# A change to a kernel

A Trainium2 kernel in raw Bass. Each change is traced through the code before it is run; then its result is given, and at the end why.

## The inputs

From the reference program:

~~~python
D_MODEL = 1024
BATCH = 1
SEQ = 256
DEPTH = 1
HEAD_DIM = 64
MOBA_HEADS = 8
DSA_HEADS = 8
N_HEADS = MOBA_HEADS + DSA_HEADS
MIX_WIDTH = N_HEADS * HEAD_DIM
MOBA_WIDTH = MOBA_HEADS * HEAD_DIM
DSA_WIDTH = DSA_HEADS * HEAD_DIM
MOBA_BLOCK = 256
MOBA_TOPK = 3
IDX_HEADS = 4
IDX_DIM = 64
DSA_TOPK_MAX = 256
N_BUCKETS = 32
MAX_DISTANCE = 4096
PEER_HEADS = 8
PEER_NKEYS = 128
PEER_EXPERTS = PEER_NKEYS * PEER_NKEYS
PEER_DKEY = 256
PEER_TOPK = 16
Q_CHUNK = 128
T_CHUNK = 128
EPS = 1e-6
PROJ_SIZES = (MOBA_WIDTH, MOBA_WIDTH, MOBA_WIDTH, DSA_WIDTH, DSA_WIDTH, DSA_WIDTH,
              IDX_HEADS * IDX_DIM, IDX_DIM, IDX_HEADS)
PROJ_WIDTH = 3 * MOBA_WIDTH + 3 * DSA_WIDTH + IDX_HEADS * IDX_DIM + IDX_DIM + IDX_HEADS
DEPTH_2 = 2
N_MIXERS = 2
ROPE_THETA = 10000.0
NORM_EPS = 1e-6
Q_BLOCK = 128
NSA_Q_HEADS = D_MODEL // HEAD_DIM
NSA_KV_HEADS = 4
NSA_GROUP = NSA_Q_HEADS // NSA_KV_HEADS
CMP_BLOCK = 32
CMP_STRIDE = 16
CMP_HIDDEN = 4 * HEAD_DIM
SEL_BLOCK = 64
def setup_inputs(seed=0):
    out = dict(first_inputs(seed))
    for name, value in second_inputs(seed + 1).items():
        if name != "x":
            out[name + "_2"] = value
    return out
def setup_inputs(seed=0):
    import zlib
    import numpy as np
    out = dict(_drawn_inputs(seed))
    spreads = {}
    factors = {'norm_attn': 7.068,
     'norm_ffn': 6.368,
     'norm_final': 7.559,
     'nsa_phi_b1_2': 44.17,
     'nsa_phi_b2_2': 41.144,
     'swa_sinks_2': 12.721,
     'ada_b_2': 3.611,
     'norm_g_2': 2.931,
     'nsa_cmp_pe_2': 4.271}
    for name, (base, spread) in spreads.items():
        noise = np.random.default_rng([zlib.crc32(name.encode()), seed]).standard_normal(out[name].shape)
        drawn = base * np.exp(spread * noise) if base else spread * noise
        out[name] = __import__('jax').numpy.asarray(drawn.astype(out[name].dtype))
    for name, factor in factors.items():
        out[name] = (out[name] * factor).astype(out[name].dtype)
    return out
~~~

## The kernel

This version passes the check below. Parts that the changes do not touch are left out, as marked.

~~~python
from contextlib import ExitStack
import numpy as np
import concourse.bass as bass
from concourse import mybir
F32 = mybir.dt.float32
F32R = mybir.dt.float32r
BF16 = mybir.dt.bfloat16
I32 = mybir.dt.int32
U32 = mybir.dt.uint32
ALU = mybir.AluOpType
ACT = mybir.ActivationFunctionType
AX = mybir.AxisListType.X
P = 128
D = 1024
DB = D // P
T = 256
TT = T // P
HD = 64
# ... lines 19 to 21 left out
SLOTS = 8
# ... lines 23 to 25 left out
HIGHS = 4
PEER_HEADS, NKEYS, TOPK = 8, 128, 16
DSA_TOPK = T // 4
N_CMP = (T - 32) // 16 + 1
# ... lines 30 to 65 left out
def shape_constants():
# ... lines 67 to 91 left out
    first = [16, 23, 32, 46, 64, 91, 128, 182]
# ... lines 93 to 125 left out
A_VALS = 24064
A_IDXF = 23808
# ... lines 128 to 132 left out
A_Q = 2560
# ... lines 134 to 140 left out
A_HID = 11520
A_KCC = 11776
A_VCC = 11840
A_GATE = 12096
A_T1, A_T2 = 19456, 19712
A_SPARE = 19968
A_SQ = 24576
A_WG = 26624
# ... lines 149 to 155 stand in the diff
A_NF = 27648
A_HIDDEN = 8192
A_HIDDEN_LOW = 9216
HIDS = 4
# ... lines 160 to 163 left out
ADA_BEFORE = dict(start=0, qk1=2 * DB, mixer1=3 * DB, out1=4 * DB, peer=5 * DB, layer2=6 * DB, mixer2=12 * DB, mlp2=14 * DB)
def two_blocks(nc, a):
    ctx = ExitStack()
    with ctx:
        def sb(name, shape, dt=F32):
            return ctx.enter_context(nc.sbuf_tensor(name, shape, dt))
# ... lines 170 to 173 left out
        S = Sem()
# ... lines 175 to 180 left out
        def at(name, where, shape, dt=F32, offset=0):
# ... lines 182 to 186 left out
        ring = at("ring", "ring", [P, SLOTS, D])
# ... lines 188 to 198 left out
        ident_b = sb("ident_b", [P, P], BF16)
        mask_b = sb("mask_b", [P, 2, T], BF16)
        cmp_b = sb("cmp_b", [P, 2, 16], BF16)
        small = sb("small", [P, 64])
        cvec = sb("cvec", [P, 2, DB])
        csilu = sb("csilu", [P, 2, DB])
        ada_b = sb("ada_b", [P, ADA_VECS, DB])
        norms = sb("norms", [P, 10, DB])
        mod = sb("mod", [P, ADA_VECS, DB])
        scl = sb("scl", [P, 6, DB])
        gate = sb("gate", [P, 4, DB])
        iw = sb("iw", [P, 2, 4])
        negmax = sb("negmax", [P, 2, 4])
        sums = sb("sums", [P, 2, 4])
# ... lines 213 to 218 stand in the diff
        bias_rows = nc.dram_tensor("bias_rows", (16, ROW_COLS), F32, kind="Internal")
        ident = const[:, C_IDENT:C_IDENT + P]
        ones = const[:, C_ONES:C_ONES + 16]
        iota = const[:, C_IOTA:C_IOTA + P]
        iota16 = const[:, C_IOTA:C_IOTA + 16]
        def A(first, *shape):
            n = int(np.prod(shape))
            v = arena[:, first:first + n]
            if len(shape) == 2:
                return v.rearrange("p (a b) -> p a b", a=shape[0])
            if len(shape) == 3:
                return v.rearrange("p (a b c) -> p a b c", a=shape[0], b=shape[1])
            if len(shape) == 4:
                return v.rearrange("p (a b c d) -> p a b c d", a=shape[0], b=shape[1], c=shape[2])
            return v
# ... lines 234 to 251 left out
        def y_wait(engine, n, t):
            if t == 0:
                engine.wait_ge(S["y_half"], n + 1)
            else:
                engine.wait_ge(S["chunk_used"], LAST_OF_Y[n] + 1)
# ... lines 257 to 269 left out
        Q2 = A(A_Q, DB, T)
        RAW = A(A_RAW, 3, T)
        KD = A(A_KD, 8, T)
        KC, VC = A(A_KC, 2, T), A(A_VC, 2, T)
        Z = A(A_Z, 2, 4, T)
# ... lines 275 to 280 stand in the diff
        RELU = A(A_RELU, 2, T)
        WG = A(A_WG, DB, 48)
        GATE = A(A_GATE, 2, 48)
        def rel(t, h):
            if t == 0:
                return banks[:, 5 - h % 2, (h % 2) * T + (h // 2) * P:(h % 2) * T + (h // 2 + 1) * P]
# ... lines 287 to 304 stand in the diff
        chunk = FIRST_CHUNK
        OUTS = {}
        n_out = 0
        for name, n in [("qk1", 18), ("wq", 16), ("u", NKEYS), ("nsa", 16), ("up2", 32), ("swa", 9), ("up3", 32)]:
            OUTS[name] = n_out
# ... lines 310 to 313 left out
        def _(sp):
            sp.dma_start(cvec[:], a["cvec"]).then_inc(S["c_loaded"], 16)
            sp.dma_start(X[:], a["x"].rearrange("a (t p) d -> p (a t) d", p=P)).then_inc(S["x_loaded"], 16)
            def load_chunk(c, more=0):
                s = c % SLOTS
                sp.wait_ge(S["chunk_used"], more + (c - SLOTS + 1))
                src = a["stream"][c] if isinstance(more, int) else a["stream"][bass.ds(more + c, 1)].rearrange("o p n -> (o p) n")
                sp.dma_start(ring[:, s, :], src).then_inc(S[f"slot{s}"], 16)
            def load_ada(i, slots, used, chunk_of_ada, landed, more=0):
                if used is not None:
                    sp.wait_ge(S["ada_used"], more + used)
                src = a["ada"][chunk_of_ada] if isinstance(more, int) else \
                    a["ada"][bass.ds(more + chunk_of_ada, 1)].rearrange("o p n -> (o p) n")
                sp.dma_start(A(slots[i % 2], D), src).then_inc(S[f"{landed}{i % 2}"], 16)
            for c in range(2 * DB):
                if c >= 4:
                    sp.wait_ge(S["ada_used"], c - 3)
                sp.dma_start(A(ADA_START[c % 4], D), a["ada"][c]).then_inc(S[f"ada1_slot{c % 4}"], 16)
            for c in range(SLOTS):
                sp.dma_start(ring[:, c, :], a["stream"][c]).then_inc(S[f"slot{c}"], 16)
# ... lines 334 to 348 left out
            sp.wait_ge(S["xt_ready"], DB // 2)
# ... lines 350 to 354 left out
            start, beside = chunk["v"] + 4, chunk["v"] + 12
            load_chunks(ahead, start)
            sp.wait_ge(S["chunk_used"], chunk["v"])
            sp.wait_ge(S["gates_ready"], GROUPS)
            sp.dma_start(ROPE_POS.bitcast(I32), a["pos"].to_broadcast([P, T])).then_inc(S["pos_loaded"], 16)
            for k in range(DB):
                load_chunk(start + k)
                if k >= 2:
                    sp.wait_ge(S["ada_used"], ADA_BEFORE["peer"] + k - 1)
                sp.dma_start(ada_ring[:, k % 2, :], a["ada"][5 * DB + k]).then_inc(S[f"ada_slot{k % 2}"], 16)
            with sp.Fori(0, 6) as r:
                for s in range(2 * DB):
                    load_chunk(beside + s, r * (2 * DB))
                    if s % 2 == 0:
                        k = s // 2
                        sp.wait_ge(S["ada_used"], r * DB + (ADA_BEFORE["layer2"] + k - 1))
                        sp.dma_start(ada_ring[:, k % 2, :], a["ada"][bass.ds(r * DB + (6 * DB + k), 1)].rearrange("o p n -> (o p) n"))\
                            .then_inc(S[f"ada_slot{k % 2}"], 16)
            ahead = chunk["nsa"]
            load_chunks(beside + 12 * DB, ahead)
            for i in range(SLOTS):
                load_chunk(ahead + i)
                if i == 0:
                    sp.dma_start(A(A_NF, D), a["norm_final"].to_broadcast([P, D])).then_inc(S["nf_loaded"], 16)
                    sp.dma_start(WG, a["wg"]).then_inc(S["wg_loaded"], 16)
                if i == 1:
                    sp.dma_start(A(A_SINK, 16), a["sinks"].to_broadcast([P, 16])).then_inc(S["sink_loaded"], 16)
                    sp.dma_start(A(A_W2, 2, 2, HD), a["w2"]).then_inc(S["phi_loaded"], 16)
                if i == 2:
                    sp.dma_start(A(A_W2D, 2, 2, HD)[:, :, 0, :], a["w2"][:, 0, :, :]).then_inc(S["phi_loaded"], 16)
# ... lines 385 to 391 stand in the diff
                if i == 6:
                    sp.dma_start(A(A_CONST, C_CMP - C_ROPE), a["const"][:, C_ROPE:C_CMP]).then_inc(S["rope_loaded"], 16)
            load_chunks(ahead + SLOTS, chunk["out2"] + SLOTS)
            ahead = chunk["out2"] + SLOTS
            for i in range(2 * DB):
                load_ada(i, ADA_LAYER3, ADA_BEFORE["mixer2"] + i - 1 if i >= 2 else None, 12 * DB + i, "ada3_slot")
            beside = chunk["mlp2"] + SLOTS
            load_chunks(ahead, beside)
            with sp.Fori(0, 4) as r:
                for k in range(DB):
                    load_chunk(beside + 2 * k, r * (2 * DB))
                    load_ada(k, ADA_LAYER3, ADA_BEFORE["mlp2"] + k - 1, 14 * DB + k, "ada_mlp", r * DB)
                    load_chunk(beside + 2 * k + 1, r * (2 * DB))
            load_chunks(beside + 8 * DB, CHUNKS)
            for t in range(TT):
                sp.wait_ge(S["x_ready"], 7 * TT + t + 1 - TT)
                sp.dma_start(a["out"][0, t * P:(t + 1) * P, :], X[:, t, :]).then_inc(S["stored"], 16)
            sp.wait_ge(S["stored"], 16 * TT)
# ... lines 410 to 430 left out
        def _(pe):
            def arrived(c):
                pe.wait_ge(S[f"slot{c % SLOTS}"], 16 * (c // SLOTS + 1))
# ... lines 434 to 439 left out
            def passes(out, w, x, start, stop, **kw):
                (wh, wl), (xh, xl) = w, x
                pe.matmul(out, wh, xh, start=start, stop=False, **kw)
                pe.matmul(out, wh, xl, start=False, stop=False, **kw)
                return pe.matmul(out, wl, xh, start=False, stop=stop, **kw)
            def columns_of(w, lo, n):
                return w[0][:, lo:lo + n], w[1][:, lo:lo + n]
            def chunk_blocks(c, out, rhs, start=True, stop=True, more=0, ready=None, middle=None):
# ... lines 448 to 454 left out
                m.then_inc(S["chunk_used"], 1)
            def out_bank(n, more=None):
                if more is None:
                    if n >= 2:
                        pe.wait_ge(S["out_taken"], n - 1)
                else:
                    pe.wait_ge(S["out_taken"], more + (n - 1))
                return banks[:, 6 + n % 2, 0:T]
            def product(name, n, rhs, chunks_each=1, at=0, out0=0, between=lambda m: None, ready=None):
                for m in range(n):
                    out = out_bank(OUTS[name] + out0 + m)
                    for q in range(chunks_each):
                        chunk_blocks(chunk[name] + at + m * chunks_each + q, out,
                                     lambda k: rhs(q * DB + k), q == 0, q == chunks_each - 1,
                                     ready=ready if m == 0 else None)
# ... lines 470 to 472 left out
            def h_tile(k, t):
                return HTH[:, k, tile[t]], HTL[:, k, tile[t]]
            def norm_transpose(n):
                for t in range(TT):
                    pe.wait_ge(S["xn_ready"], TT * n + t + 1)
                    for b in range(DB):
                        m = pe.transpose(banks[:, b // 2, (b % 2) * T + t * P:(b % 2) * T + (t + 1) * P],
                                         XN[:, t, b * P:(b + 1) * P], ident)
# ... lines 481 to 487 left out
            def ada_columns(accs, call, more=None):
                if call:
                    pe.wait_ge(S["mod_ready"], call if more is None else more + call)
                for i, acc in enumerate(accs):
                    for b in range(DB):
# ... lines 493 to 499 stand in the diff
                        k = c * per + kk
                        if ready:
# ... lines 502 to 508 stand in the diff
                    m.then_inc(S["chunk_used"], 1)
                    for n, after in rows_after:
                        if after == c:
                            broadcast_gate(n)
            def broadcast_gate(n):
# ... lines 514 to 516 left out
                for b in range(DB):
                    m = pe.matmul(banks[:, 4 + b // 4, b % 4 * P:(b % 4 + 1) * P], gate_columns(n)[:, b, :], ident,
                                  start=True, stop=True)
                m.then_inc(S["gate_rows_ready"], 1)
            def scores(s, keys, queries):
                n, t, g, kind = s["n"], s["t"], s["g"], s["kind"]
# ... lines 523 to 528 stand in the diff
                for j in range(4):
                    h = 4 * g + j
                    hp = half[h % 2]
                    pe.matmul(outs[j], queries(s, h)[hp, tile[t]], keys(s, h)[hp, 0:w], start=j < 2, stop=False,
                              skip_group_check=True)
                for j in range(4):
                    o, last = outs[j], outs[j][:, w - P:w] if w >= P else None
                    if kind in ("moba", "dsa"):
                        m = pe.matmul(o, flip, BIAS[:, 4 * g + j, T - w:T], start=False, stop=kind == "moba",
                                      skip_group_check=True)
                    if kind == "dsa":
                        m = pe.matmul(o, ident_b[:], sel_b[:, t, 0:w], start=False, stop=True, skip_group_check=True)
                    if kind in ("sel", "win"):
                        m = pe.matmul(last, ident_b[:], mask_b[:, 0, P:T], start=False, stop=True, skip_group_check=True)
# ... lines 543 to 558 left out
            def values(s, vals):
                n, t, g, w, u = s["n"], s["t"], s["g"], width(s), s["unit"]
                pe.wait_ge(S["pt_taken"], n + 1)
                if s["first"] and u >= 2:
                    pe.wait_ge(S["y_low_ready"], u - 1)
                kts = -(-w // P)
                for jj in range(2):
                    for kt in range(kts):
                        ww = min(P, w - kt * P)
                        for j in (2 * jj, 2 * jj + 1):
                            m = pe.matmul(banks[half[j % 2], 6 + u % 2, (j // 2) * P:(j // 2 + 1) * P],
                                          vals(s, 4 * g + j, kt)[0:ww], PT[0:ww, n % 2, j, kt, :],
# ... lines 571 to 585 stand in the diff
                      start=True, stop=True).then_inc(S["rows_ready"], 1)
            pe.wait_ge(S["const_loaded"], 32)
            norm_transpose(0)
            pe.wait_ge(S["ada_used"], ADA_BEFORE["qk1"])
            ada_columns([ACC1[:, v, :] for v in range(2)], 0)
            pe.wait_ge(S["narrow_split"], 1)
            pe.wait_ge(S["rows_taken"], 1)
            for t in range(TT):
                for k in range(DB):
                    if t == 0:
                        h_ready(0, k)
                    m = passes(banks[:, 4, t * P:t * P + 68], h_tile(k, t), (WIKH[:, k, :], WIKL[:, k, :]),
# ... lines 598 to 605 left out
            pe.wait_ge(S["out_taken"], OUTS["qk1"] + 18)
# ... lines 607 to 629 left out
            pe.wait_ge(S["out_taken"], OUTS["wq"] + 16)
            for t in range(TT):
                for hp in range(16):
# ... lines 633 to 639 left out
                    if t == 1 and hp % 8 == 7:
                        m.then_inc(S["chunk_used"], 1)
# ... lines 642 to 670 left out
            def experts(j, first, last, more=0):
# ... lines 672 to 680 left out
                m.then_inc(S["chunk_used"], 1)
# ... lines 682 to 698 left out
            def rope(units, u0, raw0, more):
                for i, (raw, kind, par) in enumerate(units):
                    u = u0 + i
                    pe.wait_ge(S["out_taken"], raw0 + raw + 1)
# ... lines 703 to 724 left out
            def mlp(name, norm):
# ... lines 726 to 729 left out
                def down(c, j, first=False, last=False, more=0):
# ... lines 731 to 738 left out
                    m.then_inc(S["chunk_used"], 1)
# ... lines 740 to 750 left out
                down(c0 + 63, 31, last=True)
            norm_transpose(2)
            pe.wait_ge(S["rope_loaded"], 16)
            roped_product("nsa", 16, ROPES2, 0, 2)
            for t in range(TT):
                if t == 0:
                    pe.wait_ge(S["narrow_split"], 2)
                for k in range(DB):
# ... lines 759 to 795 stand in the diff
                    return A(A_KCC, 64)[:, g * N_CMP:(g + 1) * N_CMP]
                return KD[:, g + (4 if s["kind"] == "win" else 0), :]
            def vals2(s, h, kt):
                g = s["g"]
                if s["kind"] == "cmp":
# ... lines 801 to 807 stand in the diff
            ada_columns([A(first, D) for first in A_ACC3[:2]], 5)
            mlp("2", 3)
            pe.wait_ge(S["ada_used"], ADA_BEFORE["mlp2"] + 4 * DB)
            ada_columns([A(first, D) for first in A_ACC3[2:]], 6)
# ... lines 812 to 814 left out
            for t in range(TT):
                for k in range(DB):
                    m = passes(banks[:, 4, t * P:(t + 1) * P], h_tile(k, t), columns_of(w, k * P, P), k == 0, k == DB - 1)
            m.then_inc(S["chunk_used"], 1)
            pe.wait_ge(S["rope_done"], ROPE2 + ROPE3)
            pe.wait_ge(S["vv_taken"], 3)
# ... lines 821 to 825 left out
        def _(act):
            def square_sums(n):
                for t in range(TT):
# ... lines 829 to 833 left out
                    act.activation(small[:, 16 + 2 * n + t:17 + 2 * n + t], small[:, 2 * n + t:2 * n + t + 1], ACT.Sqrt,
                                   scale=1.0 / D, bias=epsc[:]).then_inc(S["rms_ready"], 1)
            def load_roots():
                act.activation(small[:, 62:63], epsc[:], ACT.Sqrt)
            def high(c, more=None):
                slot, n = f"slot{c % SLOTS}", 16 * (c // SLOTS + 1)
                act.wait_ge(S[slot], n if more is None else more * 16 + n)
                act.activation(WH[:, c % HIGHS, :], ring[:, c % SLOTS, :], ACT.Copy).then_inc(S["high_ready"], 1)
            def used(c, more=None, between=lambda: None):
                act.wait_ge(S["chunk_used"], c + 1 if more is None else more * SLOTS + (c + 1))
                between()
                if c + HIGHS in NTH_SPLIT:
                    high(c + HIGHS, more)
            def norm(n, k, before_shift=lambda: None):
# ... lines 848 to 852 left out
                def take_high(b):
                    act.wait_ge(S["ht_by_act"], 6 * n + b + 1)
                    act.activation(HTH[:, b, :], HT[:, b, :], ACT.Copy).then_inc(S["hth_by_act"], 1)
                for b in range(6):
                    act.wait_ge(S["xt_ready"], DB // 2 * n + b // 2 + 1)
                    act.activation(HT[:, b, :], banks[:, b // 2, (b % 2) * T:(b % 2 + 1) * T], ACT.Identity,
                                   scale=scl[:, n, b:b + 1], bias=mod[:, v, b:b + 1]).then_inc(S["ht_by_act"], 1)
# ... lines 860 to 862 left out
            def take(name, n, dst, func=ACT.Copy, scale=lambda m: 1.0):
                for m in range(n):
                    used(chunk[name] + m)
                    o = OUTS[name] + m
                    act.activation(dst(m), banks[:, 6 + o % 2, 0:T], func, scale=scale(m)).then_inc(S["out_taken"], 1)
# ... lines 868 to 880 left out
            def take_probs(s):
# ... lines 882 to 886 left out
                act.activation(PT[0:ww, n % 2, :, 0:kts, :],
                               banks[0:ww, 4:6, :].rearrange("p b (j k c) -> p (b j) k c", j=2, k=2)[:, :, 0:kts, :],
                               ACT.Copy).then_inc(S["pt_taken"], 1)
            def take_values(s):
                n, u = s["n"], s["unit"]
                act.wait_ge(S["values_done"], n + 1)
# ... lines 893 to 903 stand in the diff
                        exps(steps[i + 1])
                take_probs(steps[-1])
                for s in steps[-2:]:
                    if s["last"]:
                        take_values(s)
# ... lines 909 to 911 left out
            for dst, src in [(ada_b[:], a["ada_b"]), (norms[:], a["norms"]), (valid[:], a["const"][:, C_VALID:C_VALID + 4])]:
# ... lines 913 to 930 left out
            act.activation(small[:, 42:44], small[:, 40:42], ACT.Sqrt, scale=1.0 / 64, bias=epsc[:]).then_inc(S["ik_rms"], 1)
# ... lines 932 to 936 left out
            act.activation(IKT, banks[:, 4, T:2 * T], ACT.Copy).then_inc(S["ikt_taken"], 1)
# ... lines 938 to 966 left out
            for t in range(TT):
                for q in range(4):
                    if t and q % 2:
                        act.wait_ge(S["chunk_used"], chunk["subkeys"] + q // 2 + 1)
# ... lines 971 to 974 left out
            def experts(first, last):
                c0, o0 = chunk["u"], OUTS["u"]
                def take_gelu(c, o, dst, r):
                    used(c, r)
                    act.activation(dst, banks[:, 6 + o % 2, 0:T], ACT.Gelu).then_inc(S["out_taken"], 1)
# ... lines 980 to 1028 left out
            def gated_high(j, more=0):
                src = GA[:, j, :] if isinstance(more, int) else GA[:, bass.ds(more + j, 1), :].rearrange("p o t -> p (o t)")
                act.activation(ga_parts[:, j % 2, 0, :], src, ACT.Copy).then_inc(S["ga_high_ready"], 1)
# ... lines 1032 to 1034 left out
            act.wait_ge(S["out_taken"], OUTS["u"] + NKEYS)
# ... lines 1036 to 1053 left out
            for m in range(16):
# ... lines 1055 to 1062 left out
                act.activation(dst, banks[:, 6 + o % 2, 0:T], ACT.Copy, scale=scale).then_inc(S["out_taken"], 1)
                if m == 5:
                    act.wait_ge(S["rope_done"], 2)
                    for kv, src in ((0, KC), (1, VC)):
                        if kv:
                            act.wait_ge(S["out_taken"], OUTS["nsa"] + 4)
                        for par in range(2):
                            for shift in range(2):
                                act.dma_start(Z[half[shift], kv, par::2, 0:T - 1], src[half[par], :, shift:shift + T - 1])\
                                    .then_inc(S[f"z_loaded{kv}"], 16)
            act.wait_ge(S["gate_ready"], 1)
            act.activation(GATE, banks[:, 4, 0:T].rearrange("p (t c) -> p t c", t=2)[:, :, 0:48], ACT.Exp, scale=-1.0)\
                .then_inc(S["gate_taken"], 1)
# ... lines 1076 to 1094 stand in the diff
                    at = 48 + 2 * (k % 2) + t
                    act.activation(SQUARES, y_banks(t), ACT.Square, accum_out=small[:, at:at + 1]).then_inc(S["y_sums"], 1)
                    act.wait_ge(S["y_sums"], TT * k + t + 1)
                    act.activation(small[:, at + 4:at + 5], small[:, at:at + 1], ACT.Sqrt, scale=1.0 / D, bias=epsc[:])\
                        .then_inc(S["y_rms"], 1)
            def hidden(name):
                c0, o0, base = chunk["mlp" + name], OUTS["up" + name], 32 * (int(name) - 2)
                def take_relu(c, j, more=None):
                    used(c, more)
# ... lines 1104 to 1107 left out
                    act.activation(RELU[:, j % 2, :], banks[:, 6 + (o0 + j) % 2, 0:T], ACT.Relu).then_inc(S["out_taken"], 1)
# ... lines 1109 to 1128 left out
            for m in range(9):
# ... lines 1130 to 1133 left out
                act.activation(RAW[:, m % 3, :], banks[:, 6 + o % 2, 0:T], ACT.Copy, scale=0.125 if m else 1.0)\
                    .then_inc(S["out_taken"], 1)
            used(chunk["swa"] + 9)
            act.activation(VV[:, :, 0:P], banks[:, 4, 0:T].rearrange("p (t c) -> p t c", t=2), ACT.Copy)\
                .then_inc(S["vv_taken"], 1)
# ... lines 1139 to 1145 left out
        def _(dve):
            links = [0]
            def link(ins):
                links[0] += 1
                ins.then_inc(S["dve_link"], 1)
                dve.wait_ge(S["dve_link"], links[0])
# ... lines 1152 to 1158 left out
            def mod_columns(v, n, call):
                dve.wait_ge(S["ada_summed"], call)
                dve.tensor_tensor(mod[:, v:v + n, :], banks[:, 5, 0:n * DB].rearrange("p (v b) -> p v b", v=n),
                                  ada_b[:, v:v + n, :], ALU.add).then_inc(S["mod_ready"], 1)
                dve.wait_ge(S["mod_ready"], call)
            def ada_piece(i, used, landed, slots, acc, layer, more=0, landed_more=0):
                dve.wait_ge(S[f"{landed}{i % 2}"], landed_more + 16 * (i // 2 + 1))
                dve.wait_ge(S["ada_used"], more + used)
# ... lines 1167 to 1175 left out
            def scale_column(n, norm_row):
                layer, kind = divmod(n, 2)
                v = 6 * layer + (SC2 if kind else SC1)
                dve.scalar_tensor_tensor(out=scl[:, n, :], in0=mod[:, v, :], scalar=1.0, in1=norms[:, norm_row, :],
                                         op0=ALU.add, op1=ALU.mult).then_inc(S["scl_ready"], 1)
# ... lines 1181 to 1188 left out
            def shift_banks(n):
# ... lines 1190 to 1192 left out
                for b in (6, 7):
                    dve.wait_ge(S["xt_ready"], DB // 2 * n + b // 2 + 1)
                    dve.tensor_scalar(HT[:, b, :], banks[:, b // 2, (b % 2) * T:(b % 2 + 1) * T], scl[:, n, b:b + 1],
                                      mod[:, v, b:b + 1], ALU.mult, ALU.add).then_inc(S["ht_by_dve"], 1)
# ... lines 1197 to 1208 left out
            def maxima(s):
# ... lines 1210 to 1217 left out
                dve.scalar_tensor_tensor(out=negmax[:, n % 2, :], in0=sink, scalar=-1.0, in1=negmax[:, n % 2, :],
                                         op0=ALU.mult, op1=ALU.min).then_inc(S["negmax_ready"], 1)
                dve.wait_ge(S["negmax_ready"], n + 1)
                dve.tensor_tensor(dsink[:, n % 2, :], sink, negmax[:, n % 2, :], ALU.add).then_inc(S["sink_shifted"], 1)
# ... lines 1222 to 1235 left out
            def y_low(s):
                dve.wait_ge(S["y_high_ready"], s["unit"] + 1)
                y = slice(2 * s["g"], 2 * s["g"] + 2), tile[s["t"]]
                dve.tensor_tensor(HTL[:, y[0], y[1]], banks[:, 6 + s["unit"] % 2, 0:T].rearrange("p (j c) -> p j c", j=2),
                                  HTH[:, y[0], y[1]], ALU.subtract).then_inc(S["y_low_ready"], 1)
            def attention(steps, beside=lambda i: None):
                maxima(steps[0])
                for i, s in enumerate(steps):
                    if i > 2 and steps[i - 3]["last"]:
                        y_low(steps[i - 3])
                    if i + 1 < len(steps):
                        maxima(steps[i + 1])
                    scale_probs(s)
                    beside(i)
                for s in steps[-3:]:
# ... lines 1251 to 1256 stand in the diff
            dve.tensor_tensor(csilu[:], cvec[:], ctmp[:], ALU.mult).then_inc(S["csilu_ready"], 1)
            dve.wait_ge(S["csilu_ready"], 1)
            for c in range(2 * DB):
                if c == DB:
# ... lines 1261 to 1268 left out
            dve.tensor_tensor(A(A_R, ROW_COLS)[0:16, :], banks[0:16, 4, 0:ROW_COLS],
                              A(A_E, 2 * ROW_COLS)[0:16, ROW_COLS:2 * ROW_COLS], ALU.add).then_inc(S["rows_taken"], 1)
# ... lines 1271 to 1276 left out
            dve.tensor_copy(ident_b[:], ident).then_inc(S["bf16_ready"], 1)
# ... lines 1278 to 1294 left out
            for t in range(TT):
# ... lines 1296 to 1306 left out
                dve.tensor_scalar(sel_b[:, t, 0:w], sc, PICKED / 2, NEG, ALU.is_gt, ALU.mult).then_inc(S["sel_ready"], 1)
# ... lines 1308 to 1315 left out
            def residual1(k, gated):
                dve.wait_ge(S["gate_rows_taken"], k + 1)
                for t in range(TT):
                    y_wait(dve, k, t)
                    link(dve.tensor_tensor(gated[:, t, :], y_banks(t), gate_rows(k), ALU.mult))
                    dve.tensor_tensor(X[:, t, :], X[:, t, :], gated[:, t, :], ALU.add).then_inc(S["x_ready"], 1)
# ... lines 1322 to 1329 left out
            vals, idxf = A(A_VALS, 16, 16), A(A_IDXF, 16, 16)
# ... lines 1331 to 1394 left out
            def apply_gelu(i, more=0):
# ... lines 1396 to 1398 left out
                dve.tensor_tensor(g, banks[:, 6 + o % 2, 0:T], g, ALU.mult).then_inc(S["out_taken"], 1)
            def woven(i, more=0):
                dve.wait_ge(S["out_taken"], more + (OUTS["u"] + WOVEN + i))
# ... lines 1402 to 1410 left out
            dve.tensor_scalar(pickT[:, 3, :], pickT[:, 2, :], -1.0, None, ALU.mult).then_inc(S["pick_taken"], 1)
# ... lines 1412 to 1424 left out
            for i in range(GROUPS // 2, NKEYS - WOVEN):
                dve.wait_ge(S["out_taken"], OUTS["u"] + WOVEN + i)
# ... lines 1427 to 1492 left out
            for t in range(TT):
                normalise(2, t)
                dve.scalar_tensor_tensor(out=X[:, t, :], in0=X[:, t, :], scalar=small[:, 32 + t:33 + t], in1=A(A_NF, D),
                                         op0=ALU.mult, op1=ALU.mult).then_inc(S["x_ready"], 1)
            def rope(units, u0, dst, only=None):
                for i, (raw, kind, par) in enumerate(units):
# ... lines 1499 to 1506 left out
                    dve.tensor_tensor(t1, x, COS, ALU.mult)
                    link(dve.tensor_tensor(t2, banks[:, u % 4, T:2 * T], SIN, ALU.mult))
                    dve.tensor_tensor(dst(i), t1, t2, ALU.add).then_inc(S["rope_done"], 1)
            mod_columns(6, 6, 5)
            branch_gates(2)
            norm(2, 3)
            dve.wait_ge(S["wg_loaded"], 16)
            split_narrow(WG, WGH, WGL)
# ... lines 1515 to 1524 stand in the diff
                for half_window in range(2):
                    first = 16 * half_window
                    pairs = Z[:, kv, :, first:first + 16 * N_CMP].rearrange("p h (n c two) -> p c h n two", c=8, two=2)[:, :, :, :, 0]
                    emb = A(A_PE, 2, 16)[:, kv, 8 * half_window:8 * half_window + 8]
# ... lines 1529 to 1536 stand in the diff
            attention(att2, ada_third)
            def residual2(k):
                dve.wait_ge(S["gate_rows_taken"], k + 3)
                for t in range(TT):
# ... lines 1541 to 1543 left out
                    link(dve.reciprocal(r, small[:, 52 + at:53 + at]))
                    link(dve.scalar_tensor_tensor(out=XN[:, t, :], in0=y_banks(t), scalar=r, in1=gate_rows(2 + k),
                                                  op0=ALU.mult, op1=ALU.mult))
                    dve.tensor_tensor(X[:, t, :], X[:, t, :], XN[:, t, :], ALU.add).then_inc(S["x_ready"], 1)
            def hidden(name):
                c0, o0, base = chunk["mlp" + name], OUTS["up" + name], 32 * (int(name) - 2)
# ... lines 1550 to 1554 left out
                def one(j, more=0):
                    s = j % 2
                    dve.wait_ge(S["out_taken"], more + (o0 + j + 1))
                    done = more + (base + j + 1)
                    dve.tensor_tensor(RELU[:, s, :], RELU[:, s, :], RELU[:, s, :], ALU.mult).then_inc(S["relu_squared"], 1)
# ... lines 1560 to 1605 left out
def kernel(**inputs):
# ... lines 1607 to 1614 left out
    def up_and_down(up, down):
        ups, downs = blocks(up), down.reshape(-1, P, D)
        return np.concatenate([ups[:1], np.stack([ups[1:], downs[:-1]], axis=1).reshape(-1, P, D), downs[-1:]])
    def by_partition(m, *shape):
        return np.ascontiguousarray(np.moveaxis(m.reshape(*shape, P), -1, 0))
    wi, ni, si = w["w_in"][0], w["nsa_w_in_2"][0], w["swa_w_in_2"][0]
    stream = np.concatenate([
        blocks(columns(wi, (0, 1024), (1536, 2560), (3072, 3328))),
        columns(wi, (1024, 1536), (2560, 3072)).reshape(DB, P, D),
        w["w_out"][0].reshape(DB, P, D),
        blocks(w["peer_wq"][0]),
        w["peer_subkeys"][0].reshape(2, 8, NKEYS, P).transpose(0, 3, 1, 2).reshape(2, P, D),
        w["peer_u"][0].reshape(NKEYS, NKEYS, DB, P).transpose(1, 3, 2, 0).reshape(NKEYS, P, D),
# ... lines 1628 to 1634 stand in the diff
        w["swa_w_out_2"][0].reshape(DB, P, D),
        up_and_down(w["mlp_w_up_2"][1], w["mlp_w_down_2"][1]),
    ])
    ada = np.concatenate([m.reshape(DB, P, 6, D).transpose(2, 0, 1, 3).reshape(48, P, D)
# ... lines 1639 to 1641 left out
    arrays = {
        "x": w["x"], "stream": stream, "ada": ada, "const": const, "rows": rows,
        "cvec": by_partition(np.concatenate([w["c"], w["c_2"]]), 2, DB),
        "ada_b": by_partition(np.concatenate([w["b_ada"], w["ada_b_2"]]), ADA_VECS, DB),
        "norms": by_partition(np.concatenate([w["norm_attn"], w["norm_ffn"], w["norm_g_2"].reshape(8, D)]), 10, DB),
        "tab": np.ascontiguousarray(w["rel_bias"].T),
        "wik": np.ascontiguousarray(wi[:, 3328:3396].reshape(DB, P, 68).transpose(1, 0, 2)),
# ... lines 1649 to 1655 stand in the diff
    }
    nc = bacc.Bacc("TRN2", target_bir_lowering=False, num_devices=1, dynamic_dma_scratch_size=4096)
    a = {k: nc.dram_tensor("in_" + k, v.shape, mybir.dt.from_np(v.dtype), kind="ExternalInput").ap() for k, v in arrays.items()}
    a["out"] = nc.dram_tensor("out", (1, T, D), F32, kind="ExternalOutput").ap()
# ... lines 1660 to 1662 left out
~~~

## The check

Each version is built for the chip and then run in the instruction-level simulator with its race detector on. The run must end, and the outputs must be finite and agree with the reference within bounds. A version can fail by a data race, a semaphore race, a deadlock, NaN or inf, wrong values, a read of memory that it has not written, or a refusal by the build. The simulator fills memory that was never written with NaN and refuses most reads of bytes that still belong to an earlier tile.

## Change 1, to the kernel above

~~~diff
--- before.py
+++ after.py
@@ -149,7 +149,8 @@
 A_W2 = 27008
 A_W2D = 27264
 A_PE = 27520
-A_B1 = 27552
+A_B1R = 23808
+A_HIDT = 24320
 A_B2K = 27556
 A_B2V = 27560
 A_SINK = 27624
@@ -213,6 +214,7 @@
         rsum = sb("rsum", [P, 2, 4])
         dsink = sb("dsink", [P, 2, 4])
         epsc = sb("epsc", [P, 1])
+        ones_row = sb("ones_row", [1, 60])
         valid = sb("valid", [P, 4])
         pickT = sb("pickT", [P, 4, T])
         banks = ctx.enter_context(nc.psum_tensor("banks", [P, 8, 512], F32))
@@ -275,6 +277,8 @@
         WIN = A(A_WIN, 2, 16, 60)
         VV = A(A_VV, TT, 512)
         HID = A(A_HID, 4, 60)
+        HIDT = A(A_HIDT, T)
+        window_rows = [slice(0, 60), slice(HD, HD + 60)]
         SQUARES = A(A_SQ + D, D)
         WIKH, WIKL = narrow[:, 0], narrow[:, 1]
         WGH, WGL = narrow[:, 0, :, 0:48], narrow[:, 1, :, 0:48]
@@ -287,18 +291,18 @@
             return banks[:, 6 + h % 2, (h // 2) * T:(h // 2 + 1) * T]
         tile = [slice(0, P), slice(P, T)]
         half = [slice(0, HD), slice(HD, P)]
-        def plan(kinds, unit0, step0):
+        def plan(kinds, unit0, step0, order=lambda s: 0):
             steps, unit = [], unit0
             for g in range(4):
                 for t in range(TT):
                     ks = kinds(g)
                     for n, kind in enumerate(ks):
-                        steps.append(dict(kind=kind, unit=unit, t=t, g=g, n=step0 + len(steps),
-                                          first=n == 0, last=n == len(ks) - 1))
+                        steps.append(dict(kind=kind, unit=unit, t=t, g=g, first=n == 0, last=n == len(ks) - 1))
                     unit += 1
-            return steps
+            steps.sort(key=order)
+            return [dict(s, n=step0 + i) for i, s in enumerate(steps)]
         att1 = plan(lambda g: ["moba" if g < 2 else "dsa"], 0, 0)
-        att2 = plan(lambda g: ["sel", "win", "cmp"], 8, 8)
+        att2 = plan(lambda g: ["sel", "win", "cmp"], 8, 8, lambda s: (s["g"], s["g"] == 0 and s["last"]))
         att3 = plan(lambda g: ["swa"], 16, 32)
         def width(s):
             return N_CMP if s["kind"] == "cmp" else P * (s["t"] + 1)
@@ -385,7 +389,7 @@
                     sp.dma_start(A(A_W2D, 2, 2, HD)[:, :, 1, :], a["w2"][:, 0, :, :]).then_inc(S["phi_loaded"], 16)
                 if i == 3:
                     sp.dma_start(A(A_PE, 2, 16), a["pe"]).then_inc(S["phi_loaded"], 16)
-                    sp.dma_start(A(A_B1, 4), a["b1"]).then_inc(S["phi_loaded"], 16)
+                    sp.dma_start(A(A_B1R, 512)[0:1, :], a["b1"]).then_inc(S["phi_loaded"], 16)
                 if i == 4:
                     sp.dma_start(A(A_B2K, 1), a["b2k"]).then_inc(S["phi_loaded"], 16)
                     sp.dma_start(A(A_B2V, HD)[0:1, :], a["b2v"]).then_inc(S["phi_loaded"], 16)
@@ -493,7 +497,7 @@
                         m = pe.matmul(banks[:, 5, i * DB + b:i * DB + b + 1], acc[:, b * P:(b + 1) * P], ones[:, 0:1],
                                       start=True, stop=True)
                 m.then_inc(S["ada_summed"], 1)
-            def deep(name, chunks, cols, per=1, ready=None, y=None, rows_after=()):
+            def deep(name, chunks, cols, per=1, ready=None, y=None, rows_after=(), bank=0):
                 for c in range(chunks):
                     w = arrived_split(chunk[name] + c)
                     for kk in range(per):
@@ -502,7 +506,7 @@
                             ready(k)
                         for t in range(TT):
                             for hf in range(cols // 512):
-                                m = passes(banks[:, t * (cols // 512) + hf, :], h_tile(k, t),
+                                m = passes(banks[:, bank + t * (cols // 512) + hf, :], h_tile(k, t),
                                            columns_of(w, kk * cols + hf * 512, 512), k == 0, k == DB - 1)
                             if y is not None and k == DB - 1 and t == 0:
                                 m.then_inc(S["y_half"], 1)
@@ -523,6 +527,8 @@
                 w = width(s)
                 if n >= 2:
                     pe.wait_ge(S["exp_done"], n - 1)
+                if kind == "cmp":
+                    pe.wait_ge(S["cmp_taken"], 2)
                 if kind == "dsa" and g == 2:
                     pe.wait_ge(S["sel_ready"], t + 1)
                 outs = [banks[:, 2 * (n % 2) + j % 2, (j // 2) * T:(j // 2) * T + w] for j in range(4)]
@@ -571,15 +577,19 @@
                                           start=s["first"] and j < 2 and kt == 0, stop=s["last"] and kt == kts - 1,
                                           skip_group_check=True)
                 m.then_inc(S["values_done"], 1)
-            def attention(steps, keys, queries, vals):
+            def attention(steps, keys, queries, vals, beside={}):
                 for s in steps[:2]:
                     scores(s, keys, queries)
+                if -1 in beside:
+                    beside[-1]()
                 for i, s in enumerate(steps):
                     if i + 2 < len(steps):
                         scores(steps[i + 2], keys, queries)
                     if i:
                         values(steps[i - 1], vals)
                     probs_transpose(s)
+                    if i in beside:
+                        beside[i]()
                 values(steps[-1], vals)
             pe.wait_ge(S["tab_loaded"], 32)
             pe.matmul(banks[0:16, 4, 0:ROW_COLS], A(A_TAB, 16)[0:32, :], A(A_E, 2 * ROW_COLS)[0:32, 0:ROW_COLS],
@@ -759,37 +769,49 @@
                     m = passes(banks[:, 4, t * P:t * P + 48], h_tile(k, t), (WGH[:, k, :], WGL[:, k, :]),
                                k == 0, k == DB - 1)
             m.then_inc(S["gate_ready"], 1)
+            pe.wait_ge(S["out_taken"], OUTS["nsa"] + 16)
+            deep("nsa_v", 4, 512, per=2, bank=6)
+            def phi_hidden():
+                pe.wait_ge(S["windows_ready"], 4)
+                pe.wait_ge(S["phi_loaded"], 16 * 7)
+                pe.wait_ge(S["vv_taken"], 2)
+                for q in range(4):
+                    c = chunk["phi"] + 2 * q
+                    for kv in range(2):
+                        arrived(c + kv)
+                    for l in range(4):
+                        for kv in range(2):
+                            m = pe.matmul(banks[window_rows[kv], 7, 0:T], WIN[:, kv, 4 * q + l, :],
+                                          ring[:, (c + kv) % SLOTS, l * T:(l + 1) * T], start=q == 0 and l == 0, stop=False,
+                                          skip_group_check=True)
+                            if l == 3:
+                                m.then_inc(S["chunk_used"], 1)
+                pe.wait_ge(S["ones_row_ready"], 1)
+                for kv in range(2):
+                    m = pe.matmul(banks[window_rows[kv], 7, 0:T], ones_row[0:1, 0:60], A(A_B1R, 2, T)[0:1, kv, :],
+                                  start=False, stop=True, skip_group_check=True)
+                m.then_inc(S["phi_done"], 1)
+            def phi_turned():
+                pe.wait_ge(S["hid_ready"], 2)
+                for kv in range(2):
+                    r = window_rows[kv]
+                    for mm in range(2):
+                        m = pe.transpose(banks[:, 7, T + (2 * kv + mm) * 60:T + (2 * kv + mm + 1) * 60],
+                                         HIDT[r, mm * P:(mm + 1) * P], ident[r, r])
+                m.then_inc(S["hid_turned"], 1)
+            def phi_out():
+                pe.wait_ge(S["hid_taken"], 1)
+                for mm in range(2):
+                    m = pe.matmul(banks[:, 7, 0:60], A(A_W2D, 2, P)[:, mm, :], HID[:, mm, :], start=mm == 0, stop=mm == 1)
+                for g in range(4):
+                    o = banks[0:N_CMP, 7, T + g * HD:T + (g + 1) * HD]
+                    for mm in range(2):
+                        pe.matmul(o, HID[:, 2 + mm, g * N_CMP:(g + 1) * N_CMP], A(A_W2, 2, 2, HD)[:, 1, mm, :],
+                                  start=mm == 0, stop=False)
+                    m = pe.matmul(o, ones[0:1, 0:N_CMP], A(A_B2V, HD)[0:1, :], start=False, stop=True)
+                m.then_inc(S["cmp_ready"], 1)
             pe.wait_ge(S["rope_done"], ROPE2)
-            deep("nsa_v", 4, 512, per=2)
             pe.wait_ge(S["gate_taken"], 1)
-            for kv in range(2):
-                pe.wait_ge(S["windows_ready"], 2 * (kv + 1))
-                if kv == 0:
-                    pe.wait_ge(S["phi_loaded"], 16 * 7)
-                else:
-                    pe.wait_ge(S["hid_ready"], 2)
-                for q in range(4):
-                    c = chunk["phi"] + 4 * kv + q
-                    arrived(c)
-                    for l in range(4):
-                        l2 = 4 * q + l
-                        for mm in range(2):
-                            w = ring[:, c % SLOTS, (l * 2 + mm) * P:(l * 2 + mm + 1) * P]
-                            m = pe.matmul(banks[:, 2 + mm, 0:60], w, WIN[:, kv, l2, :], start=l2 == 0, stop=l2 == 15)
-                    m.then_inc(S["chunk_used"], 1)
-            pe.wait_ge(S["hid_ready"], 4)
-            for mm in range(2):
-                m = pe.matmul(banks[:, 4, 0:60], A(A_W2D, 2, P)[:, mm, :], HID[:, mm, :], start=mm == 0, stop=mm == 1)
-            for g in range(4):
-                for mm in range(2):
-                    pe.matmul(banks[0:N_CMP, 5, g * HD:(g + 1) * HD], HID[:, 2 + mm, g * N_CMP:(g + 1) * N_CMP],
-                              A(A_W2, 2, 2, HD)[:, 1, mm, :], start=mm == 0, stop=False)
-                m = pe.matmul(banks[0:N_CMP, 5, g * HD:(g + 1) * HD], ones[0:1, 0:N_CMP], A(A_B2V, HD)[0:1, :],
-                              start=False, stop=True)
-            m.then_inc(S["cmp_ready"], 1)
-            pe.wait_ge(S["cmp_taken"], 2)
-            pe.wait_ge(S["vv_taken"], 2)
-            pe.wait_ge(S["gates2_ready"], 1)
             def keys2(s, h):
                 g = s["g"]
                 if s["kind"] == "cmp":
@@ -801,7 +823,7 @@
                     return A(A_VCC, 4, HD)[:, g, :]
                 f = g * HD + (256 if s["kind"] == "win" else 0)
                 return VV[:, kt, f:f + HD]
-            attention(att2, keys2, lambda s, h: Q2[:, h // 2, :], vals2)
+            attention(att2, keys2, lambda s, h: Q2[:, h // 2, :], vals2, {-1: phi_hidden, 0: phi_turned, 1: phi_out})
             deep("out2", 8, D, ready=lambda k: y_ready(8, k), y=2, rows_after=[(2, 4), (3, 6)])
             pe.wait_ge(S["ada_used"], ADA_BEFORE["mlp2"])
             pe.wait_ge(S["gate_rows_taken"], 4)
@@ -893,11 +915,13 @@
                 act.activation(HTH[:, 2 * s["g"]:2 * s["g"] + 2, tile[s["t"]]],
                                banks[:, 6 + u % 2, 0:T].rearrange("p (j c) -> p j c", j=2), ACT.Copy)\
                     .then_inc(S["y_high_ready"], 1)
-            def attention(steps):
+            def attention(steps, first=lambda i: None, beside=lambda i: None):
                 exps(steps[0])
                 for i, s in enumerate(steps):
+                    first(i)
                     if i:
                         take_probs(steps[i - 1])
+                    beside(i)
                     if i > 1 and steps[i - 2]["last"]:
                         take_values(steps[i - 2])
                     if i + 1 < len(steps):
@@ -1076,19 +1100,20 @@
             for c in range(4):
                 used(chunk["nsa_v"] + c)
             for t in range(TT):
-                act.activation(VV[:, t, :], banks[:, t, :], ACT.Copy).then_inc(S["vv_taken"], 1)
-            act.wait_ge(S["phi_loaded"], 16 * 7)
-            for kv in range(2):
-                act.wait_ge(S["chunk_used"], chunk["phi"] + 4 * (kv + 1))
-                for mm in range(2):
-                    act.activation(HID[:, 2 * kv + mm, :], banks[:, 2 + mm, 0:60], ACT.Gelu_apprx_tanh,
-                                   bias=A(A_B1, 4)[:, 2 * kv + mm:2 * kv + mm + 1]).then_inc(S["hid_ready"], 1)
-            for c in range(8 - HIGHS, 8):
-                used(chunk["phi"] + c)
-            act.wait_ge(S["cmp_ready"], 1)
-            act.activation(A(A_KCC, 60), banks[:, 4, 0:60], ACT.Identity, bias=A(A_B2K, 1)).then_inc(S["cmp_taken"], 1)
-            act.activation(A(A_VCC, T)[0:N_CMP, :], banks[0:N_CMP, 5, 0:T], ACT.Copy).then_inc(S["cmp_taken"], 1)
-            attention(att2)
+                act.activation(VV[:, t, :], banks[:, 6 + t, :], ACT.Copy).then_inc(S["vv_taken"], 1)
+            def take_hidden(i):
+                if i == 1:
+                    act.wait_ge(S["phi_done"], 1)
+                    for r in window_rows:
+                        act.activation(HIDT[r, :], banks[r, 7, 0:T], ACT.Gelu_apprx_tanh).then_inc(S["hid_ready"], 1)
+            def beside_att2(i):
+                if i == 2:
+                    act.wait_ge(S["cmp_ready"], 1)
+                    act.activation(A(A_KCC, 60), banks[:, 7, 0:60], ACT.Identity, bias=A(A_B2K, 1)).then_inc(S["cmp_taken"], 1)
+                    act.activation(A(A_VCC, T)[0:N_CMP, :], banks[0:N_CMP, 7, T:2 * T], ACT.Copy).then_inc(S["cmp_taken"], 1)
+                if 6 <= i < 6 + HIGHS:
+                    used(chunk["phi"] + 8 - HIGHS + i - 6)
+            attention(att2, take_hidden, beside_att2)
             def branch_squares(k):
                 for t in range(TT):
                     y_wait(act, 2 + k, t)
@@ -1251,6 +1276,7 @@
                     if s["last"]:
                         y_low(s)
             dve.memset(epsc[:], EPS).then_inc(S["eps_ready"], 1)
+            dve.memset(ones_row[:], 1.0).then_inc(S["ones_row_ready"], 1)
             dve.wait_ge(S["c_exp"], 1)
             link(dve.tensor_scalar(ctmp[:], ctmp[:], 1.0, None, ALU.add))
             link(dve.reciprocal(ctmp[:], ctmp[:]))
@@ -1515,10 +1541,6 @@
             shift_banks(2)
             dve.wait_ge(S["tables_ready"], 2)
             rope(ROPES2, 0, lambda i: KC[:, i, :] if i < 2 else Q2[:, i - 2, :] if i < 10 else KD[:, i - 10, :])
-            dve.wait_ge(S["gate_taken"], 1)
-            link(dve.tensor_scalar(GATE, GATE, 1.0, None, ALU.add))
-            link(dve.reciprocal(GATE, GATE))
-            dve.tensor_scalar(GATE[:, 0, 0:48:3], GATE[:, 0, 0:48:3], valid[:, 0:1], None, ALU.mult).then_inc(S["gates2_ready"], 1)
             dve.wait_ge(S["phi_loaded"], 16 * 7)
             for kv in range(2):
                 dve.wait_ge(S[f"z_loaded{kv}"], 64)
@@ -1529,8 +1551,15 @@
                     dve.tensor_tensor(WIN[:, kv, 8 * half_window:8 * half_window + 8, :].rearrange("p c (h n) -> p c h n", h=4),
                                       pairs, emb.unsqueeze(2).unsqueeze(2).to_broadcast([P, 8, 4, N_CMP]), ALU.add)\
                         .then_inc(S["windows_ready"], 1)
+            dve.wait_ge(S["gate_taken"], 1)
+            link(dve.tensor_scalar(GATE, GATE, 1.0, None, ALU.add))
+            link(dve.reciprocal(GATE, GATE))
+            dve.tensor_scalar(GATE[:, 0, 0:48:3], GATE[:, 0, 0:48:3], valid[:, 0:1], None, ALU.mult).then_inc(S["gates2_ready"], 1)
             dve.wait_ge(S["gates2_ready"], 1)
             def ada_third(step):
+                if step == 1:
+                    dve.wait_ge(S["hid_turned"], 1)
+                    dve.tensor_copy(A(A_HID, 240), banks[:, 7, T:T + 240]).then_inc(S["hid_taken"], 1)
                 if step % 3 != 2:
                     i = step // 3 * 2 + step % 3
                     ada_piece(i, ADA_BEFORE["mixer2"] + i, "ada3_slot", ADA_LAYER3, A(A_ACC3[i // DB], D), 1)
@@ -1628,7 +1657,7 @@
         w["peer_v"][0].reshape(NKEYS, NKEYS, D).transpose(1, 0, 2),
         blocks(columns(ni, (1024, 1536), (0, 1024), (1536, 1792), (2048, 2304))),
         columns(ni, (1792, 2048), (2304, 2560)).reshape(4, 2, P, 512).transpose(0, 2, 1, 3).reshape(4, P, D),
-        w["nsa_phi_w1_2"][0].reshape(8, 4, P, 256).transpose(0, 2, 1, 3).reshape(8, P, D),
+        w["nsa_phi_w1_2"][0].reshape(2, 4, 4, P, 256).transpose(1, 0, 3, 2, 4).reshape(8, P, D),
         w["nsa_w_out_2"][0].reshape(DB, P, D),
         up_and_down(w["mlp_w_up_2"][0], w["mlp_w_down_2"][0]),
         blocks(columns(si, (1024, 1152), (0, 1024), (1152, 1280))),
@@ -1649,7 +1678,7 @@
         "wg": np.ascontiguousarray(ni[:, 2560:2608].reshape(DB, P, 48).transpose(1, 0, 2)),
         "w2": np.ascontiguousarray(w["nsa_phi_w2_2"][0].reshape(2, 2, P, HD).transpose(2, 0, 1, 3)),
         "pe": by_partition(w["nsa_cmp_pe_2"][0], 2, 16),
-        "b1": by_partition(w["nsa_phi_b1_2"][0], 4),
+        "b1": np.ascontiguousarray(w["nsa_phi_b1_2"][0].reshape(1, 512)),
         "b2k": np.concatenate([b2[0], b2[0]]).reshape(P, 1),
         "b2v": np.ascontiguousarray(b2[1:2]),
         "sinks": w["swa_sinks_2"], "norm_final": w["norm_final"].reshape(1, D), "pos": w["positions_2"],
~~~

### Trace

1. Hunks in order.
- Offsets: `A_B1` goes; `A_B1R = 23808` (512 words) and `A_HIDT = 24320` (256 words) arrive.
- `ones_row` is [1, 60]; `HIDT` and `window_rows` (rows 0:60 and 64:124) are added.
- `plan` gains a sort; att2 is reordered for g = 0.
- The `b1` DMA goes to one row.
- `deep` gains `bank`; nsa_v uses banks 6 and 7.
- `scores` waits `cmp_taken` for cmp.
- PE attention gains `beside`; phi becomes three pieces in bank 7.
- ACT takes VV from banks 6 and 7, gelu at i = 1, cmp at i = 2, `used` at i = 6..9.
- DVE sets `ones_row`, does windows before gates, and copies HID at step 1.
- Host: phi stream order and `b1` shape.

2. Host layout. `reshape(2, 4, 4, P, 256).transpose(1, 0, 3, 2, 4)` gives (q, kv, p, l, h), so chunk 2q+kv holds l*256+h along its row. PE reads `ring[:, (c + kv) % SLOTS, l * T:(l + 1) * T]` with c = phi+2q, paired with `WIN[:, kv, 4 * q + l, :]`. For q=3, l=3 the window row is 15. The values agree. `b1` as (1,512) is kv-major, and `A(A_B1R, 2, T)[0:1, kv, :]` reads 256 per kv. This matches.

3. Space of the new offsets. B1R covers 23808..24320, HIDT 24320..24576, and A_SQ begins at 24576. The printed tenants are `A_IDXF` (23808..24064) and `A_VALS` (24064..24320), both from layer 1's expert selection. The b1 DMA follows `load_chunk(ahead + 3)`, whose chunk_used wait lies past the start of the last expert chunks, long after selection. The lines for ADA_LAYER3, A_ACC3 and A_VV are left out, so overlap with those cannot be decided here.

4. Order of att2. The key is (g, g==0 and last). Steps 0..5 are t0 sel, t0 win, t1 sel, t1 win, t0 cmp, t1 cmp, with n = 8..13. Unit 8 uses bank 6 at steps 0, 1, 4; unit 9 uses bank 7 at 2, 3, 5. `first` falls on 0 and 2, `last` on 4 and 5. Does one unit's start clear the other's bits? They are in different banks, so it does not. From step 6 the old order resumes.

5. Unit reuse. Unit 10's first values (step 6, PE i=7) wait `y_low_ready` 9. DVE calls `y_low(steps[4])` at i=7 before anything else; that needs ACT's `take_values(steps[4])` at i=6, which needs values(4), issued at PE i=5. Unit 11 first is step 9, PE i=10; y_low(5) is at DVE i=8. No cycle. The final steps keep their old order.

6. Bank 6/7 handover at nsa_v. `out_taken >= OUTS["nsa"] + 16` precedes `deep(..., bank=6)`, so ACT has emptied both output banks. RoPE products live in `banks[:, u % 4, ...]`, so moving the `rope_done` wait later meets no PSUM overlap; it still precedes the first scores on banks 0..3. `gate_taken` precedes probabilities in bank 4. `vv_taken >= 2` precedes phi's write of bank 7, and also values(0) in bank 6, which PE issues at i=1.

7. Does ACT write VV while RoPE still uses memory beneath it? Formerly PE's `rope_done` stood before deep. Now only out_taken does. Whether A_VV overlaps RAW, T1 or T2 is in left-out lines (T1 and T2 are 19456..19968). This stays unproved either way.

8. phi_hidden. Output [60, 256] at partitions 0 and 64 of bank 7: lhsT [128,60], rhs [128,256] fp32, under 512 columns. `start` at q=0,l=0 clears quadrants 0-1 for kv 0 and 2-3 for kv 1, so the interleaved groups do not disturb each other, as the Trainium skill's PSUM page gives the zero region. The bias uses `ones_row[0:1, 0:60]`, written by DVE's memset and covered by `ones_row_ready`. B1R is covered by phi_loaded 112: two w2d, w2, pe, b1, b2k, b2v are seven DMAs. chunk_used rises at l==3, kv 0 then 1, in chunk order, eight in all.

9. The semaphore circle. PE: scores 0, 1, phi_hidden (windows_ready 4, set before DVE's attention), then i=0: scores(2) waits exp_done 9, which ACT's exps(0) gives before its loop; transpose 0; phi_turned waits hid_ready 2. ACT i=0 does exps(1); i=1 `first(1)` waits phi_done, already issued, and raises hid_ready to 2 before take_probs(0). DVE step 0 waits `ada3_slot0`; SP issues it after `load_chunks(..., chunk["out2"] + SLOTS)`, whose last load needs chunk_used through phi+7, given by phi_hidden. DVE step 1 waits hid_turned from PE i=0, then gives hid_taken; PE phi_out at the end of i=1 takes it. ACT i=2 does take_probs(1), then cmp_ready, then cmp_taken 2; PE's scores(4) at i=2 waits it. Every wait points backwards.

10. Bank 7 after phi. values(2), its first attention use, is at PE i=3, after scores(4) waited cmp_taken 2. ACT's gelu reads end before phi_turned (hid_ready); DVE's read of T:T+240 ends before phi_out (hid_taken). HIDT partitions read are exactly the rows ACT wrote, so no NaN enters. HID's order (2kv+mm)*60 equals the old layout.

11. phi_turned tiles. `HIDT[r, ...]` with `ident[r, r]`: rows 0:60, then 64:124, an identity block each; start partition 64 is legal. Both row tiles write bank 7 over all 128 partitions, back to back, with nothing between kv=0's second transpose and kv=1's first. The Trainium skill's PSUM page warns that different row tiles may not write one bank × quadrant at once. Elsewhere (`scores`, `rel`) head parity picks the bank along with the row half. On silicon this is a real exposure. Both sit on one in-order engine with disjoint output columns, and whether the check models array tiles is not shown.

12. Removed waits. ACT's phi_loaded wait is gone; it reads `A_B2K` after cmp_ready, and PE had waited phi_loaded 112 earlier. PE's gates2_ready wait is gone; DVE waits it before attention. `used(phi+4..7)` at i=6..9 issues high for out2 chunks 0..3 into WH slots freed by nsa_v, before deep("out2") starts.

13. phi_out. Group starts in bank 7 follow completed groups; each g finishes mm 0, 1 and bias before the next start. ACT reads all 60 columns and 15 rows written. This holds.

14. Weighing. Order, counts, layout and bank handover close. Open are the row-tile pair in phi_turned (possible B) and unseen overlap of VV with RoPE data. The riskiest new access is the reuse of bank 7 by unit 9, closed by `pe.wait_ge(S["cmp_taken"], 2)`. The forecast is a pass, with B as the chief alternative.

Verdict before the run: it passes the check (chance of passing: 69 in 100).

### Result

The version failed with a data race.

~~~text
PsumBankConflict: PSUM bank conflict (core 0): PE WRITE(banks) and the earlier PE WRITE(banks) both use PSUM bank 7, partitions 0-31, and nothing orders them: the earlier instruction is PE instruction #6869 and engine PE is only synchronized with PE instructions through #6855. PSUM collision: two Tensor Engine matmuls from different row tiles (stationary operands at SBUF partitions 0 and 64, tiling mode 64x128) write the same PSUM bank quadrant (partitions 0-127 and 0-127) without ordering. The PE array runs different row tiles of one tiling mode concurrently; on trn2 this is NRT error 1004 (PSUM_COLLISION) at 4 or more fp32 columns per matmul and silently wrong sums at 1-2 columns.
Prior Instruction I-5509 :  PE Matmult out=[dt.float32@banks_set+3900:[[4096, 128], [1, 60]]] in=[dt.float32@const_set:[[272, 60], [1, 60]], dt.float32@arena_49_set+24448:[[32768, 60], [1, 128]]] start_tensor_calc=True stop_tensor_calc=True is_transpose=True tile_size=(64, 128) tile_position=(0, 0) 
Current Instruction I-5510 :  PE Matmult out=[dt.float32@banks_set+3960:[[4096, 128], [1, 60]]] in=[dt.float32@const_set+17472:[[272, 60], [1, 60]], dt.float32@arena_49_set+2121472:[[32768, 60], [1, 128]]] start_tensor_calc=True stop_tensor_calc=True is_transpose=True tile_size=(64, 128) tile_position=(64, 0) 
~~~

## Trying a fix

Step 11 found this. I-5509 and I-5510 are `phi_turned`'s 64x128 transposes at row tiles 0 and 64; bank 7 columns 316 and 376 (3900 and 3960 minus 3584) straddle the change of `kv`. PE must wait for the first pair's completion, and DVE for both pairs.

~~~diff
--- before.py
+++ after.py
@@ -795,9 +795,11 @@
                 pe.wait_ge(S["hid_ready"], 2)
                 for kv in range(2):
+                    if kv:
+                        pe.wait_ge(S["hid_turned"], 1)
                     r = window_rows[kv]
                     for mm in range(2):
                         m = pe.transpose(banks[:, 7, T + (2 * kv + mm) * 60:T + (2 * kv + mm + 1) * 60],
                                          HIDT[r, mm * P:(mm + 1) * P], ident[r, r])
-                m.then_inc(S["hid_turned"], 1)
+                    m.then_inc(S["hid_turned"], 1)
             def phi_out():
                 pe.wait_ge(S["hid_taken"], 1)
@@ -1559,5 +1561,5 @@
             def ada_third(step):
                 if step == 1:
-                    dve.wait_ge(S["hid_turned"], 1)
+                    dve.wait_ge(S["hid_turned"], 2)
                     dve.tensor_copy(A(A_HID, 240), banks[:, 7, T:T + 240]).then_inc(S["hid_taken"], 1)
                 if step % 3 != 2:
~~~

The increment sits on the last transpose of each `kv`, so the wait for 1 orders row tile 64 behind row tile 0. The second increment follows that wait, and DVE copies only at count 2, so neither wait is ambiguous and no circle arises. `phi_out` already waits for `hid_taken`. The remaining risk is a later fault that the first stop hid, in the reordered attention or in an arena overlap placed in left-out lines. Chance of passing: 82 in 100.

The patched version passed the check.

The run confirms that the pair in `phi_turned` was the fault, and the check reports no second one behind it; the patched version was not run on a chip. The patch cures it: PE starts kv = 1 only once the transposes of kv = 0 have completed. It gives up only the overlap of those two row tiles. The single bank 7 and all the rest of the change stay.

## Why change 1 failed

The rule is in the message and on the Trainium skill's PSUM page: different row tiles may not access one PSUM bank at the same time, and software must order them. Before the change the pair did not exist: the phi matmuls left `HID`'s layout directly in `banks[:, 2 + mm, 0:60]`, from stationary operands on all 128 partitions, and nothing was transposed.

A chip would be exposed too: the page reports the collision as measured on trn2. This kernel on a chip is not run.

The trace in hindsight. Step 11 found the exact pair and the exact rule, then let it go with "Both sit on one in-order engine with disjoint output columns, and whether the check models array tiles is not shown". The first half does not make the pair safe. The page's collision is by bank × quadrant, so disjoint columns do not help, and the rule is about two writes of the one TensorE. Issue order does not separate row tiles that the array runs concurrently. The second half bears on what the check would report, not on whether the kernel is right.

The printed code sufficed, down to the absence of a wait inside `for kv in range(2)`. The step had even noted that `scores` picks the bank by head parity, in `banks[:, 2 * (n % 2) + j % 2, ...]`, which keeps the two row halves in different banks.

Step 14 then listed this pair as "possible B", forecast a pass with B as the chief alternative, and named the reuse of bank 7 by unit 9 as the riskiest access, which the `cmp_taken` wait does order. The order in step 4 and the semaphore counts of steps 5, 9 and 12 agree with the printed code on a recount, and the patched version passed with those waits unchanged, but for DVE's on `hid_turned`.

To carry over. When a change adds matmuls or transposes of one tiling mode whose operands start at different partitions (here 0 and 64) and write one PSUM bank and quadrant, look for a completion wait or an explicit drain between them or for separate banks; one engine's issue order and disjoint columns do not order row tiles of one tiling mode.
